# A change to a kernel

A Trainium2 kernel in Tile. Each change is traced through the code before it is run; then its result is given, and at the end why.

## The inputs

From the reference program:

~~~python
D_MODEL = 1024
BATCH = 1
SEQ = 2048
DEPTH = 1
GRID_W = 64
HEAD_DIM = 64
A_HEADS = D_MODEL // (2 * HEAD_DIM)
A_KV_HEADS = A_HEADS // 4
A_WINDOW = 128
A_BLOCK = 128
B_HEADS = D_MODEL // (2 * HEAD_DIM)
B_KH_MAX = 8
B_KW = 16
D_FF = 4 * D_MODEL
EPS = 1e-6
A_WIDTH = A_HEADS * HEAD_DIM
A_KV_WIDTH = A_KV_HEADS * HEAD_DIM
B_WIDTH = B_HEADS * HEAD_DIM
IN_WIDTH = A_WIDTH + 2 * A_KV_WIDTH + 3 * B_WIDTH + 2 * D_MODEL
kernel_name = "hybrid_window_gqa_natten_gated_encoder"
_drawn_inputs = setup_inputs
def setup_inputs(seed: int = 0) -> dict:
    key = jax.random.key(seed)
    ks = jax.random.split(key, 14)
    f32 = jnp.float32
    def nrm(k, shape, scale):
        return jax.random.normal(k, shape, f32) * scale
    return {
        "x": nrm(ks[0], (BATCH, SEQ, D_MODEL), 1.0),
        "norm_mix": 1.0 + nrm(ks[1], (DEPTH, D_MODEL), 0.02),
        "w_in": nrm(ks[2], (DEPTH, D_MODEL, IN_WIDTH), D_MODEL ** -0.5),
        "b_gate": nrm(ks[3], (DEPTH, 2 * D_MODEL), 0.01),
        "sink": nrm(ks[4], (DEPTH, A_HEADS), 0.5),
        "rpb": nrm(ks[5], (DEPTH, B_HEADS, 2 * B_KH_MAX - 1, 2 * B_KW - 1), 0.1),
        "w_proj_a": nrm(ks[6], (DEPTH, A_WIDTH, D_MODEL), A_WIDTH ** -0.5),
        "w_proj_b": nrm(ks[7], (DEPTH, B_WIDTH, D_MODEL), B_WIDTH ** -0.5),
        "w_out": nrm(ks[8], (DEPTH, D_MODEL, D_MODEL), D_MODEL ** -0.5),
        "norm_mlp": 1.0 + nrm(ks[9], (DEPTH, D_MODEL), 0.02),
        "w_up": nrm(ks[10], (DEPTH, D_MODEL, D_FF), D_MODEL ** -0.5),
        "w_down": nrm(ks[11], (DEPTH, D_FF, D_MODEL), D_FF ** -0.5),
        "norm_final": 1.0 + nrm(ks[12], (D_MODEL,), 0.02),
    }
def setup_inputs(seed=0):
    import zlib
    import numpy as np
    out = dict(_drawn_inputs(seed))
    spreads = {}
    factors = {'norm_mix': 8.0,
     'b_gate': 39.19,
     'sink': 8.0,
     'rpb': 6.998,
     'norm_mlp': 9.203,
     'norm_final': 8.252}
    for name, (base, spread) in spreads.items():
        noise = np.random.default_rng([zlib.crc32(name.encode()), seed]).standard_normal(out[name].shape)
        drawn = base * np.exp(spread * noise) if base else spread * noise
        out[name] = __import__('jax').numpy.asarray(drawn.astype(out[name].dtype))
    for name, factor in factors.items():
        out[name] = (out[name] * factor).astype(out[name].dtype)
    return out
~~~

## The kernel

This version passes the check below. Parts that the changes do not touch are left out, as marked.

~~~python
from contextlib import ExitStack, nullcontext
import concourse.bass as bass
import concourse.tile as tile
from concourse import mybir
from concourse.masks import make_identity
from concourse._compat import with_exitstack
F32 = mybir.dt.float32
F32R = mybir.dt.float32r
AF = mybir.ActivationFunctionType
ALU = mybir.AluOpType
PSUM = bass.MemoryType.PSUM
DRAM = bass.MemoryType.DRAM
D = 1024
S = 2048
HD = 64
AH = 8
BH = 8
FF = 4096
EPS = 1e-6
P = 128
KC = D // P
NB = 4
BT = 512
ROWS = 32
GW = 64
NEG = -1.0e30
O_QA, O_KA, O_VA, O_QB, O_KB, O_VB, O_GA, O_GB = 0, 512, 640, 768, 1280, 1792, 2304, 3328
B_R0 = [0, 4, 12, 20]
B_NR = [12, 16, 16, 12]
B_C0 = [0, 8, 24, 40]
B_W = [24, 32, 32, 24]
B_USE = [(0, 1), (0, 2), (0, 2), (1, 2), (1, 2), (2, 2), (2, 2), (3, 1)]
T_ROWS = 26
T_RO = 12
T_COFF = [8, 8, 8, 15]
T_W = [24, 32, 32, 24]
JT = [0, 1, 1, 2]
IT = [0, 1, 1, 2]
def bias_layout():
    off, at = {}, 0
    start = []
    for j in (0, 1, 3):
        start.append(at)
        for i in (0, 1, 3):
            off[(JT[j], IT[i])] = at - start[-1]
            at += B_NR[i] * B_W[j]
        start.append(at)
    return off, start, at
def host_constants():
# ... lines 50 to 52 left out
    dist = np.abs(q - k)
# ... lines 54 to 56 left out
    at = 0
    for j in (0, 1, 3):
        for i in (0, 1, 3):
# ... lines 60 to 66 left out
            okc = (kc[None] >= cs[:, None]) & (kc[None] < cs[:, None] + 16)
            ok = okr[:, None, :, None] & okc[None, :, None, :]
            n = B_NR[i] * B_W[j]
            mb[:, at : at + n] = np.where(ok.reshape(128, n), np.float32(0), np.float32(NEG))
            at += n
    return da, mb
@with_exitstack
def encoder_layer(ctx, tc, x, norm_mix, w_in, b_gate, sink, rpb, w_pa, w_pb, w_out,
                  norm_mlp, w_up, w_down, norm_final, dist_a, mask_b, out):
    nc = tc.nc
    V, A, G, PE, SY = nc.vector, nc.scalar, nc.gpsimd, nc.tensor, nc.sync
    def pool(name, side=None, space=None, stack=None):
        kw = {"reuse_waits": "tile"} if space is not DRAM else {}
        if side:
            kw["side"] = side
        if space:
            kw["space"] = space
        return (stack or ctx).enter_context(tc.tile_pool(name=name, bufs=1, **kw))
    def pools(stack, side, tags, name):
        return {t: pool(f"{name}_{t}", side=side, stack=stack) for t in tags}
    cp = pool("cp", side="left")
    dp = pool("dp", space=DRAM)
    n_ps = [0]
    pps = {}
    def psum(tag, bufs):
        n_ps[0] += 1
        return pps[tag].tile([P, 512], F32, tag=tag, bufs=bufs, name=f"{tag}_{n_ps[0]}")
    n_t = [0]
    def T(pl, shape, dt, tag, bufs):
        n_t[0] += 1
        pl = pl[tag] if isinstance(pl, dict) else pl
        return pl.tile(shape, dt, tag=tag, bufs=bufs, name=f"{tag}_{n_t[0]}")
    ident = cp.tile([P, P], F32, name="ident")
    make_identity(nc, ident)
    g_mix = cp.tile([P, KC], F32, name="g_mix")
    g_mlp = cp.tile([P, KC], F32, name="g_mlp")
    bg = cp.tile([P, 16], F32, name="bg")
    sink_t = cp.tile([P, AH], F32, name="sink_t")
    power = cp.tile([P, 1], F32, name="power")
    G.memset(power, -0.5)
    warm = cp.tile([P, 1], F32, name="warm")
    G.memset(warm, 1.0)
    A.activation(warm, warm, AF.Square)
    def flipped(t):
        (step, n), _ = t.ap
        return bass.AP(t.tensor, t.offset + P - 1, [[step, n], [P, 4], [-16, 8], [-1, 16]])
    def bcast(ap1d, n):
        return bass.AP(ap1d.tensor, ap1d.offset, [[0, P], [1, n]])
    qs_a = [[dp.tile([P, 8, 4, P], F32, name=f"qs_a{g}{m}") for m in range(2)] for g in range(2)]
    ks_a = [dp.tile([2, P, S // 2], F32, name=f"ks_a{m}") for m in range(2)]
    vs_a = [dp.tile([2, P, 8, P], F32, name=f"vs_a{m}") for m in range(2)]
    qs_b = [dp.tile([2, P, 4, 4, P], F32, name=f"qs_b{t}") for t in range(4)]
    ks_b = [dp.tile([2, P, S], F32, name=f"ks_b{t}") for t in range(4)]
    vs_b = [dp.tile([4 * GW, 2, 8, P], F32, name=f"vs_b{t}") for t in range(4)]
    h1d = [dp.tile([D, BT], F32, name=f"h1d{b}") for b in range(2)]
    zg = [[dp.tile([2, D, BT], F32, name=f"zg{b}")] for b in range(NB)]
    y_a = [dp.tile([256, S], F32, name=f"y_a{g}") for g in range(2)]
    y_b = [dp.tile([P, S], F32, name=f"y_b{t}") for t in range(4)]
    x2d = [dp.tile([BT, D], F32, name=f"x2d{b}") for b in range(NB)]
    tabs = [dp.tile([BH, T_ROWS * w], F32, name=f"tab{n}") for n, w in enumerate((24, 32, 24))]
    pending = []
    def put(dst, src):
        pending.append((dst, src))
    def flush(keep=0):
        while len(pending) > keep:
            A.dma_start(*pending.pop(0))
    def split_weights(raw, hl):
        A.copy(hl[:, 0], raw)
        G.tensor_tensor(out=hl[:, 1], in0=raw, in1=hl[:, 0].bitcast(F32), op=ALU.subtract)
    def slice_of(parts):
        raw = T(wp, [P, KC, P], F32, "raw", 3)
        at = 0
        for ap, n in parts:
            SY.dma_start(raw[:, at : at + n, :], ap.rearrange("(k p) f -> p k f", p=P))
            at += n
        hl = T(wp, [P, 2, KC, P], F32R, "whl", 2)
        split_weights(raw, hl)
        return hl
    def cols(w, c, n=P):
        return w[:, c : c + n]
    def mm3(ps, lh, ll, rh, rl, first, last):
        PE.matmul(ps, lh, rh, start=first, stop=False)
        PE.matmul(ps, lh, rl, start=False, stop=False)
        PE.matmul(ps, ll, rh, start=False, stop=last)
    def feature_tile(ps, hl, pages):
        hi, lo = pages
        for k in range(KC):
            mm3(ps, hl[:, 0, k, :], hl[:, 1, k, :], hi[k // 4][:, k % 4, :], lo[k // 4][:, k % 4, :],
                k == 0, k == KC - 1)
    last_dma = [None]
    def load_tile(pl, tag, bufs, rows):
        t = T(pl, [P, D], F32, tag, bufs)
        last_dma[0] = SY.dma_start(t, rows).ins
        return t
    def rstd_of(pl, t, jp=None):
        st = T(pl, [P, 4], F32, "st", 4)
        junk = T(pl if jp is None else jp, [P, 512], F32, "junk", 1)
        for n in range(2):
            A.activation(junk, t[:, n * 512 : (n + 1) * 512], AF.Square, accum_out=st[:, n : n + 1])
        r = st[:, 2 : 3]
        V.scalar_tensor_tensor(out=r, in0=st[:, 0:1], scalar=D * EPS, in1=st[:, 1:2], op0=ALU.add, op1=ALU.add)
        G.tensor_tensor(out=r, in0=r, in1=power, op=ALU.pow)
        return r
    def normalised(pl, tiles, jp=None):
        for t in tiles:
            V.tensor_scalar(t, t, rstd_of(pl, t, jp), float(D) ** 0.5, ALU.mult, ALU.mult)
    def turned(ps, tiles, k):
        for t in range(4):
            PE.transpose(ps[:, t * P : (t + 1) * P], tiles[t][:, k * P : (k + 1) * P], ident)
    def add(eng, out, a, b, op=ALU.add):
        return eng.tensor_tensor(out=out, in0=a, in1=b, op=op).ins
    def split(src, hi, lo, eng):
        A.copy(hi, src)
        eng.tensor_tensor(out=lo, in0=src, in1=hi.bitcast(F32), op=ALU.subtract)
    def mm3s(ps, lh, ll, rh, rl, first, last):
        PE.matmul(ps, lh, rh, start=first, stop=False, skip_group_check=True)
        PE.matmul(ps, lh, rl, start=False, stop=False, skip_group_check=True)
        PE.matmul(ps, ll, rh, start=False, stop=last, skip_group_check=True)
    def halves(t):
        return t[:, 0:2], t[:, 2:4]
    def ring(stack, tag, shape, dt, bufs, side="right"):
        pl = pool(f"r_{tag}", side=side, stack=stack)
        return lambda: T(pl, shape, dt, tag, bufs)
    PAGE = [P, 4, BT]
# ... lines 191 to 198 left out
    def zbank(pl, bufs=1):
        n_ps[0] += 1
        return pl.tile([P, 512], F32, tag="b", bufs=bufs, name=f"zb_{n_ps[0]}")
# ... lines 202 to 215 left out
    class Junk(dict):
        def __missing__(self, tag):
            return self
        def tile(self, *a, **k):
            return in_e()[:, 0]
    def x_tiles(pl, b, bufs):
        out = []
        for t in range(4):
            xt = T(pl, [P, D], F32, "xin", bufs)
            r = b * BT + t * P
            last_dma[0] = SY.dma_start(xt, xf[r : r + P]).ins
            out.append(xt)
        return out
    ORDER = (1, 2, 5, 6, 7, 4, 3)
    def in_weights(c, w):
        return [row_half(c, w, p) for p in range(2)]
    def in_left(ws, w):
        a11, a21 = ws[0][:, :, 0:w], ws[0][:, :, w : 2 * w]
        a12, a22 = ws[1][:, :, 0:w], ws[1][:, :, w : 2 * w]
        def parts(src, eng):
            hl = in_whl()[:, :, :, 0:w]
            split(src, hl[:, 0], hl[:, 1], eng)
            return hl
# ... lines 239 to 249 left out
            yield parts({1: a11, 2: a12, 5: s1, 6: s2, 7: a21, 4: a22, 3: a12}[n], G if n in (4, 3) else V)
    def v_parts(col, b, vt, p2, v2):
        for t in range(4):
            PE.transpose(p2[:, t * P : (t + 1) * P], vt[:, t * P : (t + 1) * P], ident)
        if col == O_VA:
            vv = v2.rearrange("p (e t z d) -> p e t z d", e=2, t=4, z=2)
            p2v = p2.rearrange("p (t e d) -> p e t d", t=4, e=2)
            dst = vs_a[b // 2].rearrange("e p c d -> p e (c d)")[:, :, b % 2 * BT : (b % 2 + 1) * BT]
            out = [(dst, v2.rearrange("p (e d) -> p e d", e=2))]
        else:
            vv = v2.rearrange("p (r e c z d) -> p r e c z d", r=2, e=2, c=2, z=2)
            p2v = p2.rearrange("p (c r e d) -> p r e c d", c=2, r=2, e=2)
            dst = vs_b[(col - O_VB) // P].rearrange("w e c d -> w e (c d)")[:, :, 2 * b * P : 2 * b * P + 2 * P]
            v4 = v2.rearrange("p (r e d) -> p r e d", r=2, e=2)
            out = [(dst[r * P : r * P + P], v4[:, r]) for r in range(2)]
        z = 3 if col == O_VA else 4
        hi, lo = (vv[(slice(None),) * z + (n,)] for n in range(2))
        A.copy(hi.bitcast(F32R), p2v)
        V.tensor_tensor(out=lo.bitcast(F32R), in0=p2v, in1=hi, op=ALU.subtract)
        return out
    def qk_parts(col, b, src, t2):
        th, tl = t2[:, 0], t2[:, 1]
        if O_QB <= col < O_KB:
            pv = src.rearrange("p (r j c) -> p j r c", r=8, j=4)
            hv, lv, hr, lr = (flipped(t) for t in (th, tl, th.bitcast(F32R), tl.bitcast(F32R)))
            A.copy(hr, pv)
            V.tensor_tensor(out=lr, in0=pv, in1=hv, op=ALU.subtract)
        else:
            scale = 1.0 if col == O_KA else 0.125
            A.activation(th.bitcast(F32R), src, AF.Copy, scale=scale)
            V.scalar_tensor_tensor(out=tl.bitcast(F32R), in0=src, scalar=scale, in1=th,
                                   op0=ALU.mult, op1=ALU.subtract)
        parts = [(e, t2[e * 64 : e * 64 + 64]) for e in range(2)]
        if col < O_KA:
            dst, h = qs_a[col // 256][b // 2], col // P % 2 * 2
            dst = dst.rearrange("(z p) i h q -> z p i h q", z=2)
            return [(dst[z, :, b % 2 * 4 : b % 2 * 4 + 4, h + e, :], t[:, z].rearrange("p (i q) -> p i q", i=4))
                    for e, t in parts for z in range(2)]
        if O_QB <= col < O_KB:
            dst = qs_b[(col - O_QB) // P]
            return [(dst[e, z * 64 : z * 64 + 64, :, b, :], t[:, z].rearrange("p (j q) -> p j q", j=4))
                    for e, t in parts for z in range(2)]
        dst, o = (ks_a[b // 2], b % 2 * BT) if col == O_KA else (ks_b[(col - O_KB) // P], b * BT)
        return [(dst[e].rearrange("(z p) t -> p z t", z=2)[:, :, o : o + BT], t) for e, t in parts]
    def is_v(col):
        return col == O_VA or O_VB <= col < O_GA
    def in_result(col, b, src, in_psum):
        if col < O_VB and col != O_VA:
            for dst, t in qk_parts(col, b, src, in_e()):
                SY.dma_start(dst, t)
            return
        if in_psum:
            t = in_e()[:, 0]
            A.copy(t, src)
            src = t
        if is_v(col):
            for dst, t in v_parts(col, b, src, zbank(tpool, 2), in_v2()):
                SY.dma_start(dst, t)
        else:
            f = (col - O_GA) // P
            SY.dma_start(zg[b][0][f // 8, (f % 8) * P : (f % 8 + 1) * P, :], src)
    def in_quad(c, w, lf, right, ybanks=ypool, zbanks=zpool):
        na = w // P
        x, y, z = [None] * 2, [None] * 2, [None] * 2
        c1, u2, c22 = [None] * 2, [None] * 2, [None] * 2
        for n in ORDER:
            hl, (rh, rl) = next(lf), right[n]
            for a in range(na):
                if n == 1:
                    x[a] = zbank(xpool[a])
                elif n == 5:
                    z[a] = zbank(zbanks[a])
                elif n == 6:
                    y[a] = zbank(ybanks[a])
                ps = {1: x, 2: x, 5: z, 3: z, 6: y, 7: y, 4: y}[n][a]
                at = slice(a * P, (a + 1) * P)
                for k in range(4):
                    mm3s(ps, hl[:, 0, k, at], hl[:, 1, k, at], rh[:, k], rl[:, k], k == 0 and n in (1, 5, 6), k == 3)
                first, second = c + a * P, c + w + a * P
                if n == 1:
                    c1[a] = in_c()
                    A.copy(c1[a], ps)
                elif n == 2:
                    in_result(first, 0, ps, True)
                elif n == 6:
                    u2[a] = in_c()
                    add(V, u2[a], ps, c1[a])
                elif n == 7:
                    c22[a] = in_c()
                    add(V, c22[a], ps, c1[a])
                    add(V, c22[a], z[a], c22[a])
                    in_result(second, 1, c22[a], False)
                elif n == 4:
                    add(V, c1[a], ps, c1[a])
                    in_result(second, 0, c1[a], False)
                elif n == 3:
                    add(V, u2[a], ps, u2[a])
                    in_result(first, 1, u2[a], False)
            yield
    def scaled(out, ps, k):
        A.activation(out, ps, AF.Copy, scale=g_mix[:, k : k + 1])
    def scaled_less(out, ps, k, t):
        V.scalar_tensor_tensor(out=out, in0=ps, scalar=g_mix[:, k : k + 1], in1=t, op0=ALU.mult, op1=ALU.subtract)
    QUADS = [(O_KA, P), (O_QA, 256), (O_QB, 256), (O_KB, 256), (O_VB, 256)]
    QUADS += [(O_GA + n * BT, 256) for n in range(4)]
    def row_half(c, w, p):
        t = kvw() if w == P else in_raw()
        SY.dma_start(t, w_in[0][p * BT : (p + 1) * BT, c : c + 2 * w].rearrange("(k p) f -> p k f", p=P))
        return t
# ... lines 359 to 365 left out
    with tc.issue_after(last_dma[0]), nc.allow_non_contiguous_dma(reason="small per-feature vectors"):
# ... lines 367 to 370 left out
    right = {n: (in_page[n](), in_page[n]()) for n in (1, 2)}
    tbanks = [(tpool, 2), (zpool[0], 1), (tpool, 2), (zpool[1], 1), (ypool[0], 1), (ypool[1], 1)]
    for k in range(KC):
        ps = zbank(*tbanks[k % 6])
# ... lines 375 to 389 left out
        right[n] = (in_page[n](), in_page[n]())
    def page_parts(n, t, eng):
        for s, h, l in zip(halves(t), *map(halves, right[n])):
            split(s, h, l, eng)
    for k in range(KC):
        ps = zbank(*tbanks[k % 6])
# ... lines 396 to 411 left out
        right[n] = (in_page[n](), in_page[n]())
# ... lines 413 to 430 left out
    def bias_tables():
        rp = rpb[0]
        for n, (w, lo_rel) in enumerate(((24, -8), (32, -8), (24, -15))):
            tb = in_e()[0:BH].rearrange("h a b -> h (a b)")[:, 0 : T_ROWS * w]
            tb3 = tb.rearrange("h (r w) -> h r w", w=w)
            G.memset(tb, 0.0)
            ncol = min(w, 15 - lo_rel + 1)
            first = 15 + lo_rel
            SY.dma_start(tb3[:, T_RO - 7 : T_RO + 8, 0:ncol], rp[:, :, first : first + ncol])
            SY.dma_start(tabs[n], tb)
    for q in range(2, len(QUADS)):
        if q == 7:
            bias_tables()
# ... lines 444 to 462 left out
    s_w = ExitStack()
    wp = pools(s_w, "right", ("raw", "whl", "z", "v2"), "w")
    s_h = ExitStack()
    hpl = [pool(f"hT{n}", side="left", stack=s_h) for n in range(4)]
    s_a = ExitStack()
    ap_ = pools(s_a, "left", ("dist", "biasa", "qa", "ka", "va", "sa", "ph", "pl", "ya", "sta"), "a")
    hp = {}
    for b in (2, 3):
        hi, lo = [], []
        for p in range(2):
            h, l = (T(hpl[2 * (b - 2) + p], PAGE, F32R, "hT", 2) for _ in range(2))
# ... lines 474 to 480 left out
        hp[b] = hi, lo
    def qk_tile(col, scale, tiled=False):
        hl = slice_of([(cols(w_in[0], col), KC)])
        yield
        for b in (2, 3):
            ps = psum("mm", 2)
            feature_tile(ps, hl, hp[b])
            out = qk_parts(col, b, ps, T(wp, [P, 2, BT], F32, "z", 2))
            for dst, t in out:
                SY.dma_start(dst, t)
            yield
    def v_tile(col):
        hl = slice_of([(cols(w_in[0], col), KC)])
        yield
        for b in (2, 3):
            ps = psum("mm", 2)
            feature_tile(ps, hl, hp[b])
            vt = T(wp, [P, 2, BT], F32, "z", 2)[:, 0]
            A.copy(vt, ps)
            out = v_parts(col, b, vt, psum("mm", 2), T(wp, [P, 1024], F32, "v2", 1))
            for dst, t in out:
                SY.dma_start(dst, t)
            yield
    dist = T(ap_, [P, 384], F32, "dist", 1)
    SY.dma_start(dist, dist_a)
    bias_a = [None] * 2
    def make_bias_a(g):
        t = T(ap_, [P, 4, 384], F32, "biasa", 2)
        for h in range(4):
            G.tensor_scalar(t[:, h], dist, 2.0 ** -(4 * g + h + 1), 1.0, ALU.mult, ALU.mult)
        bias_a[g] = t
    done, began = [], []
    def attn_a(g, i):
        c0, c1 = (1 if i == 0 else 0), (2 if i == 15 else 3)
        lo, hi = c0 * P, c1 * P
        n = hi - lo
        base = (i - 1) * P
        q = T(ap_, [P, 4, P], F32R, "qa", 3)
        began.append(SY.dma_start(q.bitcast(F32), qs_a[g][i // 8][:, i % 8]).ins)
        ka = T(ap_, [P, 2, 384], F32R, "ka", 3)
        half = S // 2
        cuts = [lo] + [c for c in (half - base,) if lo < c < hi] + [hi]
        pieces = [(a, c, (base + a) // half, (base + a) % half) for a, c in zip(cuts, cuts[1:])]
        for a, c, m, o in pieces:
            SY.dma_start(ka[:, 0, a:c].bitcast(F32), ks_a[m][g, :, o : o + c - a])
            SY.dma_start(ka[0:64, 1, a:c].bitcast(F32), ks_a[m][g, 64:128, o : o + c - a])
            SY.dma_start(ka[64:128, 1, a:c].bitcast(F32), ks_a[m][g, 0:64, o : o + c - a])
        v = T(ap_, [P, 3, P], F32R, "va", 4)
        for a, c, m, o in pieces:
            SY.dma_start(v[:, a // P : c // P, :].bitcast(F32),
                         vs_a[m][g, :, o // P : (o + c - a) // P, :])
        s = T(ap_, [P, 4, 384], F32, "sa", 4)
        st = T(ap_, [P, 5, 4], F32, "sta", 6)
        mx, nm, sm, es, ri = (st[:, k, :] for k in range(5))
        for h in range(4):
            ps = psum("s", 3)
            PE.matmul(ps[:, :n], q[:, h, :], ka[:, 0, lo:hi], start=True, stop=False)
            PE.matmul(ps[:, :n], q[:, h, :], ka[:, 1, lo:hi], start=False, stop=True)
            V.tensor_tensor_reduce(out=s[:, h, lo:hi], in0=ps[:, :n], in1=bias_a[g][:, h, lo:hi], scale=1.0,
                                   scalar=sink_t[:, 4 * g + h : 4 * g + h + 1], op0=ALU.add, op1=ALU.max,
                                   accum_out=mx[:, h : h + 1])
        V.tensor_scalar(nm, mx, -1.0, None, ALU.mult)
        V.tensor_tensor(out=es, in0=sink_t[:, 4 * g : 4 * g + 4], in1=nm, op=ALU.add)
        A.activation(es, es, AF.Exp)
        for h in range(4):
            A.activation(s[:, h, lo:hi], s[:, h, lo:hi], AF.Exp, bias=nm[:, h : h + 1], accum_out=sm[:, h : h + 1])
        V.tensor_tensor(out=sm, in0=sm, in1=es, op=ALU.add)
        V.reciprocal(ri, sm)
        for h in range(4):
            G.tensor_scalar(s[:, h, lo:hi], s[:, h, lo:hi], ri[:, h : h + 1], 1.0, ALU.mult, ALU.mult)
        yield
        po = psum("av", 1)
        for c in range(c0, c1):
            pt = psum("pt", 2)
            for h in range(4):
                PE.transpose(pt[:, h * P : (h + 1) * P], s[:, h, c * P : (c + 1) * P], ident)
            ph = T(ap_, [P, 512], F32R, "ph", 3)
            pl = T(ap_, [P, 512], F32R, "pl", 3)
            A.copy(ph, pt)
            V.tensor_tensor(out=pl, in0=pt, in1=ph.bitcast(F32), op=ALU.subtract)
            PE.matmul(po, v[:, c, :], ph, start=c == c0, stop=False)
            last = PE.matmul(po, v[:, c, :], pl, start=False, stop=c == c1 - 1).ins
        done.append(last)
        t = T(ap_, [64, 512], F32, "ya", 2)
        A.copy(t, po[64:128, :])
        V.tensor_tensor(out=t, in0=po[0:64, :], in1=t, op=ALU.add)
        flush()
        put(y_a[g].rearrange("(h d) t -> d h t", d=64)[:, :, i * P : (i + 1) * P],
            t.rearrange("d (h q) -> d h q", h=4))
    def chain(gens):
        now = None
        for g in gens:
            next(g)
            if now is not None:
                yield from now
            now = g
        yield from now
    def drive(units, live, last, ahead=2):
        for u in units:
            next(u)
            live.append(u)
            if len(live) > ahead:
                next(live.pop(0), None)
        while last and live:
            next(live.pop(0), None)
    def paced(filler, pieces, total, lag):
        for n in pieces:
            at = n * 32 // total - lag
            with tc.issue_after(done[at]) if at >= 0 else nullcontext():
                next(filler, None)
    def gate_tile(f, blocks):
        hl = slice_of([(cols(w_in[0], O_GA + f * P), KC)])
        yield
        for b in blocks:
            ps = psum("mm", 2)
            feature_tile(ps, hl, hp[b])
            z = T(wp, [P, 2, BT], F32, "z", 2)[:, 0]
            A.copy(z, ps)
            A.dma_start(zg[b][0][f // 8, (f % 8) * P : (f % 8 + 1) * P, :], z)
            yield
    dense = [qk_tile(O_KA, 1.0), v_tile(O_VA)]
    dense += [qk_tile(O_QA + t * P, 0.125) for t in range(4)]
    for t in range(4):
        dense.append(qk_tile(O_KB + t * P, 0.125))
        dense.append(qk_tile(O_QB + t * P, 1.0, tiled=True))
        dense.append(v_tile(O_VB + t * P))
    fill = chain(dense + [gate_tile(f, (2, 3)) for f in range(16)])
    for g in range(2):
        make_bias_a(g)
    live = []
    drive((attn_a(g, i) for g in range(2) for i in range(7)), live, False)
    paced(fill, range(12), 24, 3)
    flush()
    drive((attn_a(g, i) for g in range(2) for i in range(7, 16)), live, True)
    paced(fill, range(12, 24), 24, 3)
    del done[:]
    flush()
    s_a.close()
    s_b = ExitStack()
    bp = pools(s_b, "right", ("masks", "biasb1", "kb0", "qb", "biasb0", "kb1"), "b")
    bp.update(pools(s_b, "left", ("vb", "sb", "phb", "plb", "yb", "stb"), "b"))
    boff, bstart, btotal = bias_layout()
    masks = T(bp, [P, btotal], F32, "masks", 1)
    with tc.issue_after(began[20]):
        SY.dma_start(masks, mask_b)
    jstart = {0: bstart[0], 1: bstart[2], 2: bstart[4]}
    jlen = {0: bstart[1] - bstart[0], 1: bstart[3] - bstart[2], 2: bstart[5] - bstart[4]}
    n_bias = [0]
    def make_bias_b(h, jt):
        j = (0, 1, 3)[jt]
        w = B_W[j]
        n_bias[0] += 1
        t = T(bp, [P, 1280], F32, f"biasb{n_bias[0] % 2}", 2)
        for i in (0, 1, 3):
            n = B_NR[i] * w
            o = boff[(jt, IT[i])]
            first = h * T_ROWS * w + (B_R0[i] - 8 * i - 7 + T_RO) * w + (B_C0[j] - 16 * j - 15 + T_COFF[j])
            src = bass.AP(tabs[jt].tensor, tabs[jt].offset + first, [[w, 8], [1, 16], [1, n]])
            with tc.issue_after(began[20]):
                SY.dma_start(t[:, o : o + n], src)
        G.tensor_tensor(out=t[:, : jlen[jt]], in0=t[:, : jlen[jt]],
                        in1=masks[:, jstart[jt] : jstart[jt] + jlen[jt]], op=ALU.add)
        return t
    def load_k(h):
        k = T(bp, [P, S], F32R, f"kb{h % 2}", 1)
        SY.dma_start(k.bitcast(F32), ks_b[h // 2][h % 2])
        return k
    def attn_b(h, j, k, bias):
        e, t = h % 2, h // 2
        w, jt = B_W[j], JT[j]
        kp = 4 * w
        q = T(bp, [P, 2, 4, P], F32R, "qb", 3)
        qv = qs_b[t][e, :, j]
        SY.dma_start(q[:, 0].bitcast(F32), qv)
        SY.dma_start(q[0:64, 1].bitcast(F32), qv[64:128])
        SY.dma_start(q[64:128, 1].bitcast(F32), qv[0:64])
        yield
        v = T(bp, [P, 8, P], F32R, "vb", 3)
        for r in range(4):
            SY.dma_start(v[r * w : (r + 1) * w].bitcast(F32), vs_b[t][r * GW + B_C0[j] : r * GW + B_C0[j] + w, e])
        st = T(bp, [P, 4, 4], F32, "stb", 6)
        mx, nm, sm, ri = (st[:, n, :] for n in range(4))
        kv = k.rearrange("p (r c) -> p r c", c=GW)
        s = []
        for i in range(4):
            n = B_NR[i] * w
            ps = psum("s", 3)
            for z in range(2):
                PE.matmul(ps[:, :n], q[:, z, i, :], kv[:, B_R0[i] : B_R0[i] + B_NR[i], B_C0[j] : B_C0[j] + w],
                          start=z == 0, stop=z == 1)
            o = boff[(jt, IT[i])]
            si = T(bp, [P, 512], F32, "sb", 12)
            V.tensor_tensor_reduce(out=si[:, :n], in0=ps[:, :n], in1=bias[:, o : o + n], scale=1.0, scalar=-3.0e38,
                                   op0=ALU.add, op1=ALU.max, accum_out=mx[:, i : i + 1])
            s.append(si)
        V.tensor_scalar(nm, mx, -1.0, None, ALU.mult)
        for i in range(4):
            n = B_NR[i] * w
            A.activation(s[i][:, :n], s[i][:, :n], AF.Exp, bias=nm[:, i : i + 1], accum_out=sm[:, i : i + 1])
        V.reciprocal(ri, sm)
        for i in range(4):
            n = B_NR[i] * w
            G.tensor_scalar(s[i][:, :n], s[i][:, :n], ri[:, i : i + 1], 1.0, ALU.mult, ALU.mult)
        yield
        flush()
        po = psum("av", 1)
        first = True
        for pair in range(4):
            pt = psum("pt", 2)
            at, pieces = 0, []
            for c in (2 * pair, 2 * pair + 1):
                i0, ni = B_USE[c]
                for i in range(i0, i0 + ni):
                    rr = (4 * c - B_R0[i]) * w
                    PE.transpose(pt[:kp, at + (i - i0) * P : at + (i - i0 + 1) * P], s[i][:, rr : rr + kp], ident)
                pieces.append((c, i0, ni, at))
                at += ni * P
            ph = T(bp, [P, 512], F32R, "phb", 3)
            pl = T(bp, [P, 512], F32R, "plb", 3)
            A.copy(ph[:kp, :at], pt[:kp, :at])
            V.tensor_tensor(out=pl[:kp, :at], in0=pt[:kp, :at], in1=ph[:kp, :at].bitcast(F32), op=ALU.subtract)
# ... lines 702 to 712 left out
        V.tensor_tensor(out=y, in0=po[0:64, :], in1=y, op=ALU.add)
        put(y_b[t].rearrange("(e d) (i j t) -> e d i j t", e=2, i=4, j=4)[e, :, :, j, :],
            y.rearrange("d (i t) -> d i t", i=4))
    def all_b():
        for h in range(BH):
            k = load_k(h)
            for j in range(4):
                if j != 2:
                    bias = make_bias_b(h, JT[j])
                u = attn_b(h, j, k, bias)
                next(u)
                yield u
    def ahead_of(units, n):
        ready = []
        for u in units:
            ready.append(u)
            if len(ready) > n:
                yield ready.pop(0)
        yield from ready
    units = ahead_of(all_b(), 1)
    drive((next(units) for _ in range(15)), live, False)
    paced(fill, range(22), 44, 4)
    flush()
    drive(units, live, True)
    flush()
    s_b.close()
    s_pg = ExitStack()
    p4 = pools(s_pg, "right", ("page", "yraw", "z"), "m")
    def load_y(b):
        yh, yl = [], []
        for n in range(2):
            h = T(p4, [P, 4, BT], F32R, "page", 4)
            l = T(p4, [P, 4, BT], F32R, "page", 4)
            for c in range(4):
                raw = T(p4, [P, BT], F32, "yraw", 6)
                src = (y_a[c // 2][(c % 2) * P : (c % 2 + 1) * P] if n == 0 else y_b[c])[:, b * BT : (b + 1) * BT]
                SY.dma_start(raw, src)
                hc, lc = h[:, c], l[:, c]
                if n == 1:
                    raw = flipped(raw)
                    hc, lc = (t.rearrange("p (r j c) -> p j r c", r=8, j=4) for t in (hc, lc))
                A.copy(hc, raw)
                V.tensor_tensor(out=lc, in0=raw, in1=hc.bitcast(F32), op=ALU.subtract)
            yh.append(h)
            yl.append(l)
        return yh, yl
    first_y = load_y(0)
    paced(fill, range(22, 44), 44, 4)
    s_h.close()
    h2d = [dp.tile([D, BT], F32, name=f"h2d{b}") for b in range(NB)]
    s_wo = ExitStack()
    pwo = pool("pwo", side="left", stack=s_wo)
    ph2 = pool("ph2", side="left", stack=s_wo)
    p4x = pools(s_wo, "left", ("xr", "junk", "st", "mh", "ml"), "m")
    wo = []
    def load_wo(n):
        rv = T(p4x, [P, D], F32, "xr", 4)
        SY.dma_start(rv, w_out[0][n * P : (n + 1) * P, :])
        hl = T(pwo, [P, 2, D], F32R, "wo", 8)
        A.copy(hl[:, 0], rv)
        V.tensor_tensor(out=hl[:, 1], in0=rv, in1=hl[:, 0].bitcast(F32), op=ALU.subtract)
        wo.append(hl)
    def x2_tiles(pl, tag, bufs, b):
        return [load_tile(pl, tag, bufs, x2d[b][t * P : (t + 1) * P]) for t in range(4)]
    pms = []
    n_b = [0]
    def bank():
        n_b[0] += 1
        return pms[(n_b[0] - 1) % 8].tile([P, 512], F32, tag="b", bufs=1, name=f"b_{n_b[0]}")
    ats = [None] + [[dp.tile([P, 2, BT], F32, name=f"at{n}_{k}") for k in range(16)] for n in range(1, 8)]
    s_up = ExitStack()
    up_page, up_rings = {}, {}
    def up_homes(*tags):
        made = {}
        for t in tags:
            shape, dt, bufs = {"raw": (PAGE, F32, 5), "whla": ([P, 2, 4, 256], F32R, 1), "whlb": ([P, 2, 4, 256], F32R, 2),
                               "S": ([P, 4, 256], F32, 2), "rb": (PAGE, F32, 1), "chunk": ([P, BT], F32, 4),
                               "c": ([P, BT], F32, 11)}.get(t, (PAGE, F32R, 2))
            made[t] = ring(s_up, f"u{t}", shape, dt, bufs)
            if t[:2] == "bh":
                up_page[int(t[2])] = made[t]
        up_rings.update(made)
    n_whl = [0]
    def up_whl():
        n_whl[0] += 1
        return (up_rings["whla"] if n_whl[0] % 3 == 1 else up_rings["whlb"])()
    def up_weights(q):
        ws = []
        for p in range(2):
            w = up_rings["raw"]()
            SY.dma_start(w, w_up[0][p * BT : (p + 1) * BT, q * BT : (q + 1) * BT].rearrange("(k p) f -> p k f", p=P))
            ws.append(w)
        return ws
    def up_left(ws):
        a11, a21 = ws[0][:, :, 0:256], ws[0][:, :, 256:512]
        a12, a22 = ws[1][:, :, 0:256], ws[1][:, :, 256:512]
        out = {}
        def parts(src, eng):
            hl = up_whl()
            split(src, hl[:, 0], hl[:, 1], eng)
            return hl
# ... lines 814 to 827 left out
    h2s_d = {n: dp.tile([BT, BT], F32, name=f"h2sum{n}") for n in (5, 6, 7, 4)}
    def ahead(k):
        b = {}
        for j, p in ((0, 0), (1, 0), (1, 1), (0, 1)):
            b[p, j] = up_rings["chunk"]()
            SY.dma_start(b[p, j], h2d[2 + j][p * BT + k * P : p * BT + (k + 1) * P, :])
        t1, t3, t2, t4 = b[0, 0], b[0, 1], b[1, 1], b[1, 0]
        for n, out, x, y in ((5, t1, t3, t1), (7, t3, t2, t3), (6, t2, t2, t1), (4, t4, t4, t2)):
            yield
            add(V, out, x, y, ALU.subtract)
            SY.dma_start(h2s_d[n][k * P : (k + 1) * P, :], out)
    def up_right(m):
        right = {}
        def block(b, j, p):
            SY.dma_start(b, h2d[2 * m + j][p * BT : (p + 1) * BT, :].rearrange("(k p) t -> p k t", p=P))
            return b
        def parts(n, src):
            hi, lo = up_page[n](), up_page[n]()
            for s, h, l, e in zip(halves(src), halves(hi), halves(lo), (V, G if m and n in (4, 3) else V)):
                split(s, h, l, e)
            right[n] = (hi, lo)
        def less(out, a, c):
            for o, x, y in zip(halves(out), halves(a), halves(c)):
                add(V, o, x, y, ALU.subtract)
        def made(n):
            b = up_rings["raw"]()
            SY.dma_start(b, h2s_d[n].rearrange("(k p) t -> p k t", p=P))
            return b
# ... lines 856 to 882 left out
        parts(3, b22)
    def squared(c, src=None):
        A.activation(c, c if src is None else src, AF.Relu)
        A.activation(c, c, AF.Square)
    def up_quad(m, q, lf, right, spread):
        x, y, z = [None] * 2, [None] * 2, [None] * 2
        c1, u2, c11, c22 = [None] * 2, [None] * 2, [None] * 2, [None] * 2
        def keep(n, a, c):
            SY.dma_start(ats[n][2 * q + a][:, m], c)
# ... lines 892 to 943 left out
    def up_start():
        up_homes("raw", "whla", "whlb", "bh1", "bh5", "S")
        rights = up_right(0)
        next(rights)
        started.extend((rights, up_left(up_weights(0))))
    for b in range(NB):
# ... lines 950 to 987 left out
        flush()
        normalised(p4x, tiles)
        for k in range(KC):
            ps = psum("av", 1) if b < NB - 1 else psum("s", 3)
            for t in range(4):
                PE.transpose(ps[:, t * P : (t + 1) * P], tiles[t][:, k * P : (k + 1) * P], ident)
            ht = T(ph2, [P, BT], F32, "h2s", 2)
            A.activation(ht, ps, AF.Copy, scale=g_mlp[:, k : k + 1])
# ... lines 996 to 1004 left out
        right = next(rights)
# ... lines 1006 to 1032 left out
    rows = [ring(s_dn, tag, [P, BT], F32, 8) for tag in "XYZW"]
    X, Y, Z, W = ([r() for _ in range(8)] for r in rows)
    SY.dma_start(gf, bcast(norm_final, D))
    G.tensor_scalar(gf, gf, float(D) ** 0.5, 1.0, ALU.mult, ALU.mult)
    def left(n, k, part=None):
        raw, hl = da(), dah()
        use = slice(0, 2) if part is None else slice(part, part + 1)
        SY.dma_start(raw[:, use], ats[n][k][:, use])
        split(raw[:, use], hl[:, 0, use], hl[:, 1, use], V)
        return hl
    def w_block(k, p, j):
        f = 4 * (k // 2) + 2 * p + k % 2
        w = dw()
        SY.dma_start(w, w_down[0][f * P : (f + 1) * P, j * BT : (j + 1) * BT])
        return w
    t2 = [None] * 16
    def make_t2(k):
        b11, b12, b22 = w_block(k, 0, 0), w_block(k, 0, 1), w_block(k, 1, 1)
        t2[k] = t2_()
        add(V, b12, b22, b12, ALU.subtract)
        add(V, t2[k], b12, b11)
    def right_raw(n, k):
        if n == 6:
            return t2[k]
        w = w_block(k, *{1: (0, 0), 2: (1, 0), 7: (0, 0), 5: (1, 1), 3: (1, 1), 4: (1, 0)}[n])
        if n not in (7, 5, 4):
            return w
        t = dt()
        add(V, t, *((t2[k], w) if n == 7 else (w, t2[k])), ALU.subtract)
        return t
    def right_(n, k):
        hl = dwh()
        split(right_raw(n, k), hl[:, 0], hl[:, 1], V)
        return hl
    def row_of(i, t):
        return (t // 4) * 1024 + i * BT + (t % 4) * P
    def add_x2(c, i, j, t):
        r = row_of(i, t)
        xt = x2_()
        SY.dma_start(xt, x2d[r // BT][r % BT : r % BT + P, j * BT : (j + 1) * BT])
        add(V, c, c, xt)
    sums = {}
    def squares(c, i, j, t):
        if (i, t) not in sums:
            sums[i, t] = st_()
        junk = junk_()
        A.activation(junk, c, AF.Square, accum_out=sums[i, t][:, j : j + 1])
    def finish(c, i, t):
        st = sums[i, t]
        r = st[:, 2 : 3]
        V.scalar_tensor_tensor(out=r, in0=st[:, 0:1], scalar=D * EPS, in1=st[:, 1:2], op0=ALU.add, op1=ALU.add)
        G.tensor_tensor(out=r, in0=r, in1=power, op=ALU.pow)
        o = out[0, row_of(i, t) : row_of(i, t) + P]
        late, early = 1 - i, i
        V.scalar_tensor_tensor(out=c[late], in0=c[late], scalar=r, in1=gf[:, late * BT : (late + 1) * BT],
                               op0=ALU.mult, op1=ALU.mult)
        A.activation(c[early], c[early], AF.Copy, scale=r)
        for j in range(2):
            SY.dma_start(o[:, j * BT : (j + 1) * BT], c[j])
    def early(c, i, t):
        j = i
        squares(c, i, j, t)
        add(V, c, c, gf[:, j * BT : (j + 1) * BT], ALU.mult)
# ... lines 1096 to 1128 left out
            def products(t, k):
                at = slice((t % 4) * P, (t % 4 + 1) * P)
                mm3s(banks[t], lf[:, 0, t // 4, at], lf[:, 1, t // 4, at], rt[:, 0], rt[:, 1], k == 0, k == 15)
# ... lines 1132 to 1155 left out
_INS = ["x", "norm_mix", "w_in", "b_gate", "sink", "rpb", "w_proj_a", "w_proj_b", "w_out",
        "norm_mlp", "w_up", "w_down", "norm_final"]
_OUTS = [((1, 2048, 1024), "float32")]
def kernel(**inputs):
# ... lines 1160 to 1168 left out
    for name, a in named:
        arrays[f"in_{name}_dram"] = a
        args.append(nc.dram_tensor(f"in_{name}_dram", a.shape, _mybir.dt.from_np(a.dtype), kind="ExternalInput").ap())
    for i, (shape, dtype) in enumerate(_OUTS):
        dt = _mybir.dt.from_np(_np.dtype(dtype))
        args.append(nc.dram_tensor(f"out_{i}_dram", shape, dt, kind="ExternalOutput").ap())
# ... lines 1175 to 1177 left out
    got = tuple(r.results[0][f"out_{i}_dram"] for i in range(len(_OUTS)))
    return got[0]
~~~

## The check

Each version is built for the chip and then run in the instruction-level simulator with its race detector on. The run must end, and the outputs must be finite and agree with the reference within bounds. A version can fail by a data race, a semaphore race, a deadlock, NaN or inf, wrong values, a read of memory that it has not written, or a refusal by the build. The simulator fills memory that was never written with NaN and refuses most reads of bytes that still belong to an earlier tile. Tile gives a tile its slot at its first write; tiles of one tag take their slots in the order in which the code first writes them, while other ready work may be reordered; a deadlock over slots is found when the kernel is built. The race detector takes semaphore waits and drains, with what follows from them, as order. Queue order serves between TensorE's matmuls and transposes, except in the row-tile case below; on another engine it does not order a compute instruction's write after an earlier compute instruction's read, whatever the distance. It also counts as data races, when nothing orders them, two engines on one PSUM bank and 32-partition quadrant, reads included; two matmuls from different row tiles of one tiling mode into one bank and quadrant; and two Pool instructions in which different Q7 cores both read or both write the same 16 partitions, the cores being counted from each operand's start partition. A wait on an engine's compute instruction covers its earlier compute instructions. Most reads of SBUF or PSUM bytes last written under another tensor's name are refused, padding included.

## Change 1, to the kernel above

~~~diff
--- before.py
+++ after.py
@@ -67,6 +67,7 @@
             okc = (kc[None] >= cs[:, None]) & (kc[None] < cs[:, None] + 16)
             ok = okr[:, None, :, None] & okc[None, :, None, :]
             n = B_NR[i] * B_W[j]
+            ok = ok.reshape(128, B_NR[i] // 4, 4, B_W[j]).transpose(0, 1, 3, 2)
             mb[:, at : at + n] = np.where(ok.reshape(128, n), np.float32(0), np.float32(NEG))
             at += n
     return da, mb
@@ -117,7 +118,7 @@
     vs_a = [dp.tile([2, P, 8, P], F32, name=f"vs_a{m}") for m in range(2)]
     qs_b = [dp.tile([2, P, 4, 4, P], F32, name=f"qs_b{t}") for t in range(4)]
     ks_b = [dp.tile([2, P, S], F32, name=f"ks_b{t}") for t in range(4)]
-    vs_b = [dp.tile([4 * GW, 2, 8, P], F32, name=f"vs_b{t}") for t in range(4)]
+    vs_b = [dp.tile([4 * GW, 4, 512], F32, name=f"vs_b{t}") for t in range(4)]
     h1d = [dp.tile([D, BT], F32, name=f"h1d{b}") for b in range(2)]
     zg = [[dp.tile([2, D, BT], F32, name=f"zg{b}")] for b in range(NB)]
     y_a = [dp.tile([256, S], F32, name=f"y_a{g}") for g in range(2)]
@@ -259,9 +260,8 @@
         else:
             vv = v2.rearrange("p (r e c z d) -> p r e c z d", r=2, e=2, c=2, z=2)
             p2v = p2.rearrange("p (c r e d) -> p r e c d", c=2, r=2, e=2)
-            dst = vs_b[(col - O_VB) // P].rearrange("w e c d -> w e (c d)")[:, :, 2 * b * P : 2 * b * P + 2 * P]
-            v4 = v2.rearrange("p (r e d) -> p r e d", r=2, e=2)
-            out = [(dst[r * P : r * P + P], v4[:, r]) for r in range(2)]
+            dst = vs_b[(col - O_VB) // P].rearrange("(x r s) b f -> x r s b f", r=2, s=2)
+            out = [(dst[:, :, i, b], v2[i * GW : (i + 1) * GW].rearrange("p (r f) -> p r f", r=2)) for i in range(2)]
         z = 3 if col == O_VA else 4
         hi, lo = (vv[(slice(None),) * z + (n,)] for n in range(2))
         A.copy(hi.bitcast(F32R), p2v)
@@ -269,9 +269,14 @@
         return out
     def qk_parts(col, b, src, t2):
         th, tl = t2[:, 0], t2[:, 1]
-        if O_QB <= col < O_KB:
-            pv = src.rearrange("p (r j c) -> p j r c", r=8, j=4)
-            hv, lv, hr, lr = (flipped(t) for t in (th, tl, th.bitcast(F32R), tl.bitcast(F32R)))
+        if O_QB <= col < O_VB:
+            if col < O_KB:
+                pv = src.rearrange("p (r j c) -> p j r c", r=8, j=4)
+                hv, hr, lr = (flipped(t) for t in (th, th.bitcast(F32R), tl.bitcast(F32R)))
+            else:
+                pv = src.rearrange("p (q r x) -> p q r x", q=2, r=4)
+                hv, hr, lr = (t.rearrange("p (q x r) -> p q r x", q=2, r=4)
+                              for t in (th, th.bitcast(F32R), tl.bitcast(F32R)))
             A.copy(hr, pv)
             V.tensor_tensor(out=lr, in0=pv, in1=hv, op=ALU.subtract)
         else:
@@ -437,6 +442,7 @@
             ncol = min(w, 15 - lo_rel + 1)
             first = 15 + lo_rel
             SY.dma_start(tb3[:, T_RO - 7 : T_RO + 8, 0:ncol], rp[:, :, first : first + ncol])
+            G.tensor_scalar(tb, tb, 8.0, 1.0, ALU.mult, ALU.mult)
             SY.dma_start(tabs[n], tb)
     for q in range(2, len(QUADS)):
         if q == 7:
@@ -465,7 +471,7 @@
     s_h = ExitStack()
     hpl = [pool(f"hT{n}", side="left", stack=s_h) for n in range(4)]
     s_a = ExitStack()
-    ap_ = pools(s_a, "left", ("dist", "biasa", "qa", "ka", "va", "sa", "ph", "pl", "ya", "sta"), "a")
+    ap_ = pools(s_a, "left", ("biasa1", "ka1", "va1", "sa", "ph", "pl", "ya", "sta", "qa", "ka0", "va0", "biasa0", "dist"), "a")
     hp = {}
     for b in (2, 3):
         hi, lo = [], []
@@ -505,11 +511,19 @@
     SY.dma_start(dist, dist_a)
     bias_a = [None] * 2
     def make_bias_a(g):
-        t = T(ap_, [P, 4, 384], F32, "biasa", 2)
+        t = T(ap_, [P, 4, 384], F32, f"biasa{g}", 1)
         for h in range(4):
             G.tensor_scalar(t[:, h], dist, 2.0 ** -(4 * g + h + 1), 1.0, ALU.mult, ALU.mult)
         bias_a[g] = t
     done, began = [], []
+    kas = [T(ap_, [P, 2, S], F32R, f"ka{g}", 1) for g in range(2)]
+    vas = [T(ap_, [P, 16, P], F32R, f"va{g}", 1) for g in range(2)]
+    def load_kv(g, m):
+        k, kd = kas[g][:, :, m * (S // 2) : (m + 1) * (S // 2)], ks_a[m][g]
+        SY.dma_start(k[:, 0].bitcast(F32), kd)
+        SY.dma_start(k[0:64, 1].bitcast(F32), kd[64:128])
+        SY.dma_start(k[64:128, 1].bitcast(F32), kd[0:64])
+        SY.dma_start(vas[g][:, 8 * m : 8 * m + 8].bitcast(F32), vs_a[m][g])
     def attn_a(g, i):
         c0, c1 = (1 if i == 0 else 0), (2 if i == 15 else 3)
         lo, hi = c0 * P, c1 * P
@@ -517,25 +531,14 @@
         base = (i - 1) * P
         q = T(ap_, [P, 4, P], F32R, "qa", 3)
         began.append(SY.dma_start(q.bitcast(F32), qs_a[g][i // 8][:, i % 8]).ins)
-        ka = T(ap_, [P, 2, 384], F32R, "ka", 3)
-        half = S // 2
-        cuts = [lo] + [c for c in (half - base,) if lo < c < hi] + [hi]
-        pieces = [(a, c, (base + a) // half, (base + a) % half) for a, c in zip(cuts, cuts[1:])]
-        for a, c, m, o in pieces:
-            SY.dma_start(ka[:, 0, a:c].bitcast(F32), ks_a[m][g, :, o : o + c - a])
-            SY.dma_start(ka[0:64, 1, a:c].bitcast(F32), ks_a[m][g, 64:128, o : o + c - a])
-            SY.dma_start(ka[64:128, 1, a:c].bitcast(F32), ks_a[m][g, 0:64, o : o + c - a])
-        v = T(ap_, [P, 3, P], F32R, "va", 4)
-        for a, c, m, o in pieces:
-            SY.dma_start(v[:, a // P : c // P, :].bitcast(F32),
-                         vs_a[m][g, :, o // P : (o + c - a) // P, :])
+        ka, v = kas[g], vas[g]
         s = T(ap_, [P, 4, 384], F32, "sa", 4)
         st = T(ap_, [P, 5, 4], F32, "sta", 6)
         mx, nm, sm, es, ri = (st[:, k, :] for k in range(5))
         for h in range(4):
             ps = psum("s", 3)
-            PE.matmul(ps[:, :n], q[:, h, :], ka[:, 0, lo:hi], start=True, stop=False)
-            PE.matmul(ps[:, :n], q[:, h, :], ka[:, 1, lo:hi], start=False, stop=True)
+            PE.matmul(ps[:, :n], q[:, h, :], ka[:, 0, base + lo : base + hi], start=True, stop=False)
+            PE.matmul(ps[:, :n], q[:, h, :], ka[:, 1, base + lo : base + hi], start=False, stop=True)
             V.tensor_tensor_reduce(out=s[:, h, lo:hi], in0=ps[:, :n], in1=bias_a[g][:, h, lo:hi], scale=1.0,
                                    scalar=sink_t[:, 4 * g + h : 4 * g + h + 1], op0=ALU.add, op1=ALU.max,
                                    accum_out=mx[:, h : h + 1])
@@ -558,8 +561,8 @@
             pl = T(ap_, [P, 512], F32R, "pl", 3)
             A.copy(ph, pt)
             V.tensor_tensor(out=pl, in0=pt, in1=ph.bitcast(F32), op=ALU.subtract)
-            PE.matmul(po, v[:, c, :], ph, start=c == c0, stop=False)
-            last = PE.matmul(po, v[:, c, :], pl, start=False, stop=c == c1 - 1).ins
+            PE.matmul(po, v[:, i - 1 + c, :], ph, start=c == c0, stop=False)
+            last = PE.matmul(po, v[:, i - 1 + c, :], pl, start=False, stop=c == c1 - 1).ins
         done.append(last)
         t = T(ap_, [64, 512], F32, "ya", 2)
         A.copy(t, po[64:128, :])
@@ -608,75 +611,81 @@
     for g in range(2):
         make_bias_a(g)
     live = []
+    for g in range(2):
+        load_kv(g, 0)
     drive((attn_a(g, i) for g in range(2) for i in range(7)), live, False)
     paced(fill, range(12), 24, 3)
     flush()
+    for g in range(2):
+        load_kv(g, 1)
     drive((attn_a(g, i) for g in range(2) for i in range(7, 16)), live, True)
     paced(fill, range(12, 24), 24, 3)
     del done[:]
     flush()
     s_a.close()
     s_b = ExitStack()
-    bp = pools(s_b, "right", ("masks", "biasb1", "kb0", "qb", "biasb0", "kb1"), "b")
+    bp = pools(s_b, "right", ("masks", "braw", "biass", "biasl", "kb0", "qb", "kb1"), "b")
     bp.update(pools(s_b, "left", ("vb", "sb", "phb", "plb", "yb", "stb"), "b"))
     boff, bstart, btotal = bias_layout()
     masks = T(bp, [P, btotal], F32, "masks", 1)
     with tc.issue_after(began[20]):
         SY.dma_start(masks, mask_b)
     jstart = {0: bstart[0], 1: bstart[2], 2: bstart[4]}
-    jlen = {0: bstart[1] - bstart[0], 1: bstart[3] - bstart[2], 2: bstart[5] - bstart[4]}
-    n_bias = [0]
     def make_bias_b(h, jt):
         j = (0, 1, 3)[jt]
         w = B_W[j]
-        n_bias[0] += 1
-        t = T(bp, [P, 1280], F32, f"biasb{n_bias[0] % 2}", 2)
+        t = T(bp, [P, 40 * w], F32, "biasl" if jt == 1 else "biass", 1 if jt == 1 else 2)
+        raw = T(bp, [P, 512], F32, "braw", 1)[:, : 16 * w]
+        first = h * T_ROWS * w + (T_RO - 11) * w + (B_C0[j] - 16 * j - 15 + T_COFF[j])
+        src = bass.AP(tabs[jt].tensor, tabs[jt].offset + first, [[w, 8], [1, 16], [1, 16 * w]])
+        with tc.issue_after(began[20]):
+            SY.dma_start(raw, src)
         for i in (0, 1, 3):
             n = B_NR[i] * w
             o = boff[(jt, IT[i])]
-            first = h * T_ROWS * w + (B_R0[i] - 8 * i - 7 + T_RO) * w + (B_C0[j] - 16 * j - 15 + T_COFF[j])
-            src = bass.AP(tabs[jt].tensor, tabs[jt].offset + first, [[w, 8], [1, 16], [1, n]])
-            with tc.issue_after(began[20]):
-                SY.dma_start(t[:, o : o + n], src)
-        G.tensor_tensor(out=t[:, : jlen[jt]], in0=t[:, : jlen[jt]],
-                        in1=masks[:, jstart[jt] : jstart[jt] + jlen[jt]], op=ALU.add)
+            at = (B_R0[i] - 8 * i + 4) * w
+            out, mask, rows = t[:, o : o + n], masks[:, jstart[jt] + o : jstart[jt] + o + n], raw[:, at : at + n]
+            G.tensor_tensor(out=out.rearrange("p (q x r) -> p q x r", x=w, r=4),
+                            in0=rows.rearrange("p (q r x) -> p q x r", x=w, r=4),
+                            in1=mask.rearrange("p (q x r) -> p q x r", x=w, r=4), op=ALU.add)
         return t
     def load_k(h):
-        k = T(bp, [P, S], F32R, f"kb{h % 2}", 1)
-        SY.dma_start(k.bitcast(F32), ks_b[h // 2][h % 2])
+        k = T(bp, [P, 2, S], F32R, f"kb{h % 2}", 1)
+        kd = ks_b[h // 2][h % 2]
+        SY.dma_start(k[:, 0].bitcast(F32), kd)
+        SY.dma_start(k[0:64, 1].bitcast(F32), kd[64:128])
+        SY.dma_start(k[64:128, 1].bitcast(F32), kd[0:64])
         return k
     def attn_b(h, j, k, bias):
         e, t = h % 2, h // 2
         w, jt = B_W[j], JT[j]
         kp = 4 * w
-        q = T(bp, [P, 2, 4, P], F32R, "qb", 3)
-        qv = qs_b[t][e, :, j]
-        SY.dma_start(q[:, 0].bitcast(F32), qv)
-        SY.dma_start(q[0:64, 1].bitcast(F32), qv[64:128])
-        SY.dma_start(q[64:128, 1].bitcast(F32), qv[0:64])
+        q = T(bp, [P, 4, P], F32R, "qb", 3)
+        SY.dma_start(q.bitcast(F32), qs_b[t][e, :, j])
         yield
         v = T(bp, [P, 8, P], F32R, "vb", 3)
-        for r in range(4):
-            SY.dma_start(v[r * w : (r + 1) * w].bitcast(F32), vs_b[t][r * GW + B_C0[j] : r * GW + B_C0[j] + w, e])
+        SY.dma_start(v[: 4 * w].rearrange("p (b c) d -> p b (c d)", b=4).bitcast(F32),
+                     vs_b[t][4 * B_C0[j] : 4 * (B_C0[j] + w), :, e * 256 : e * 256 + 256])
         st = T(bp, [P, 4, 4], F32, "stb", 6)
         mx, nm, sm, ri = (st[:, n, :] for n in range(4))
-        kv = k.rearrange("p (r c) -> p r c", c=GW)
+        kv = k.rearrange("p z (q f) -> p z q f", q=8)
         s = []
         for i in range(4):
             n = B_NR[i] * w
             ps = psum("s", 3)
             for z in range(2):
-                PE.matmul(ps[:, :n], q[:, z, i, :], kv[:, B_R0[i] : B_R0[i] + B_NR[i], B_C0[j] : B_C0[j] + w],
+                PE.matmul(ps[:, :n], q[:, i, :],
+                          kv[:, z, B_R0[i] // 4 : (B_R0[i] + B_NR[i]) // 4, 4 * B_C0[j] : 4 * (B_C0[j] + w)],
                           start=z == 0, stop=z == 1)
             o = boff[(jt, IT[i])]
             si = T(bp, [P, 512], F32, "sb", 12)
             V.tensor_tensor_reduce(out=si[:, :n], in0=ps[:, :n], in1=bias[:, o : o + n], scale=1.0, scalar=-3.0e38,
                                    op0=ALU.add, op1=ALU.max, accum_out=mx[:, i : i + 1])
             s.append(si)
-        V.tensor_scalar(nm, mx, -1.0, None, ALU.mult)
+        V.tensor_scalar(nm, mx, -0.125, None, ALU.mult)
         for i in range(4):
             n = B_NR[i] * w
-            A.activation(s[i][:, :n], s[i][:, :n], AF.Exp, bias=nm[:, i : i + 1], accum_out=sm[:, i : i + 1])
+            A.activation(s[i][:, :n], s[i][:, :n], AF.Exp, bias=nm[:, i : i + 1], scale=0.125, accum_out=sm[:, i : i + 1])
         V.reciprocal(ri, sm)
         for i in range(4):
             n = B_NR[i] * w
@@ -731,7 +740,7 @@
         yield from ready
     units = ahead_of(all_b(), 1)
     drive((next(units) for _ in range(15)), live, False)
-    paced(fill, range(22), 44, 4)
+    paced(fill, range(20), 40, 4)
     flush()
     drive(units, live, True)
     flush()
@@ -757,7 +766,7 @@
             yl.append(l)
         return yh, yl
     first_y = load_y(0)
-    paced(fill, range(22, 44), 44, 4)
+    paced(fill, range(20, 44), 40, 4)
     s_h.close()
     h2d = [dp.tile([D, BT], F32, name=f"h2d{b}") for b in range(NB)]
     s_wo = ExitStack()
@@ -988,7 +997,7 @@
         flush()
         normalised(p4x, tiles)
         for k in range(KC):
-            ps = psum("av", 1) if b < NB - 1 else psum("s", 3)
+            ps = psum("av", 1) if b < NB - 1 or k % 3 == 0 else psum("pt", 2)
             for t in range(4):
                 PE.transpose(ps[:, t * P : (t + 1) * P], tiles[t][:, k * P : (k + 1) * P], ident)
             ht = T(ph2, [P, BT], F32, "h2s", 2)
~~~

### Trace

1. The hunks, in order.
- `host_constants`: mask columns become (q, x, r) per block.
- `vs_b`: [256, 2, 8, 128] becomes [256, 4, 512].
- `v_parts`: new destination and source views for V of B.
- `qk_parts`: K of B is written permuted and no longer takes 0.125.
- `bias_tables`: a Pool multiply by 8 before the store.
- `ap_` pools: new order; `biasa`, `ka`, `va` become one pool per g.
- `kas`, `vas`, `load_kv`: whole-sequence K and V replace per-unit loads in `attn_a`.
- `drive` sites: `load_kv(g, 0)` and `load_kv(g, 1)` are added.
- `bp` pools: `braw`, `biass`, `biasl`; `kb` doubles, `qb` halves.
- `make_bias_b`, `load_k`, `attn_b`: one raw load, permuted add, swapped K copy, single Q copy, Exp with scale 0.125.
- `paced`: 22 of 44 becomes 20 of 40, and the rest runs to 43.
- Last hunk: the last block's transposes use `av` and `pt` instead of `s`.

2. K of B. A block of 512 tokens is 8 rows of 64. `pv = src.rearrange("p (q r x) -> p q r x", q=2, r=4)` maps token q·256+r·64+x, and the output view "(q x r)" stores it at q·256+x·4+r. The tuple is three long and unpacked to `hv, hr, lr` in both branches. `ks_b` keeps offset b·512, so S becomes 8 groups of 256. `kv[:, z, B_R0[i] // 4 : ..., 4 * B_C0[j] : 4 * (B_C0[j] + w)]`: for i=0 the groups are 0..3 and n=12w; i=1, 1..5; i=2, 3..7; i=3, 5..8. All starts and counts divide by 4. For j=3 the columns run 160..256, inside the group. N is at most 512, one bank.

3. Does dropping the second Q copy lose a product? Old: Q (hi;lo) and (lo;hi) against K (hi;lo). New: Q (hi;lo) against K (hi;lo) and (lo;hi), from `k[0:64, 1]` ← `kd[64:128]` and the reverse. The four products are the same.

4. Scale. K of B had 0.125 from the else branch; now scores are 8 times larger. The table is multiplied by 8, `nm` is -0.125·mx, and Exp uses `scale=0.125`. The Trainium skill's ScalarE page gives func(scale·in + bias), so the exponent is 0.125·(s − mx). A mask of -1e30 still becomes zero. `tabs` is read only in `make_bias_b`. `tb` is fully memset before the multiply, so the Pool reads no unwritten byte; all three steps are on one tile, which gives the waits.

5. V of B. In `p2`, partition i·64+x and chunk t=2c+r hold row 4c+2r+i. `v2` is (r e c z d). `dst[:, :, i, b]` addresses row x·4+r·2+i, with f=(e c z d) of 512; the source `v2[i * GW : (i + 1) * GW]` has the same [64, 2, 512]. The read takes rows 4·C0 to 4·(C0+w) and columns e·256..+256, into v index 2b+c. Partition is 4(x−C0)+r. The probability chunk `s[i][:, rr : rr + kp]` with rr=(4c−B_R0[i])·w is one q group in the same x·4+r order. The value product itself is left out, but printed V indices and transposes agree. All 256 rows are written: x 64, r 2, i 2, for b=0,1 in the first phase and 2,3 in the filler.

6. Bias. `first` uses T_RO−11=1 row and `at` adds B_R0−8i+4: the sum is the old T_RO+B_R0−8i−7. `at` is 4w for i=0 (ends 16w), 0 for i=1 (ends 16w), 0 for i=3 (ends 12w). At h=0 the starts are 24−7, 32−15, 24−8, positive; the last element is 24w+coff+14 within a head's 26w. Output (q x r), raw (q r x) read as q x r, and the mask transposed (0,1,3,2) match. Three free dims, start partition 0, SBUF only: Pool can take it. The three outputs cover 12w+16w+12w=40w, so nothing unwritten is read.

7. Could bias slots cycle? Units are generated one ahead. `biass` has 2: h0j0, h0j3, then h1j0 takes h0j0's, whose scores came at pull 0, while h1j0 is built at pull 3. h1j3 is built at pull 6, after h0j3's scores at pull 3. `biasl` for h1 is built at pull 4; its last reader, h0j2, ran at pull 2. `braw` is consumed by the adds just after its load. No cycle.

8. `attn_a`. i=0: base −128, lo 128, columns 0..256, V chunks 0,1. i=6: 640..1024, exactly the first half. i=7: 768..1152, after `load_kv(g, 1)`. i=15: 1792..2048, V 14,15. Are `ks_a[1]` and `vs_a[1]` written before that load? Twelve filler pieces are six tiles of two blocks: KA, VA and four QA. They are.

9. Pool overlap. `masks`, `braw` and the bias pools now reach the top of the left side, where `dist`, `biasa0`, `va0`, `ka0` lie. They are issued after `began[20]`, which is g=0, i=13, while i=14 and 15 still need `biasa0`. Could the SY queue put a waiting `braw` load before those Q loads? The first write depends on the release, and the release on all readers, so it is placed after them; `issue_after` only adds a lower bound. Closed.

10. Space. A phase, left: 6144+16384+8192+24576+6144+6144+4096+576+6144+16384+8192+6144+1536 = 110656, `hT` 65536, right `wp` 12288+16384+8192+4096 = 40960: 217152 plus under 1 KiB of printed `cp`. The old B phase: right 40960+12800+10240+8192+12288+10240+8192=102912; left 65536+12288+24576+6144+6144+384, or 115072 without the unprinted `yb`: 217984. That passed, above 208 KiB (212992), so the scratch is evidently not all reserved. The A phase is below it.

11. New B phase, right: 40960+12800+2048+7680+5120+16384+6144+16384=107520, 4608 more. Left with `yb` as two slots of 2048, like `ya`: 119168. Total 226688, plus `cp` about 736: 227424 against 229376 (224 KiB). It fits by about 1.9 KiB if no scratch is held; `yb` and the setup in `kernel` are left out, so a risk stays.

12. `paced`. The first call's top index is 19·32//40−4=11; 15 units with two held give 13 finished. The second's top is 43·32//40−4=30 of 32. Filler yields: 34 tiles × 2 = 68 = 24+20+24. Heads 4..7 need 12 of the 20 pieces, traced before h=4 is generated, because 15 pulls build units 0..15, heads 0..3.

13. Last hunk: k=0,3,6 use `av`, the others `pt` with 2, its own count elsewhere. Whether those pools are open at the last block is not printed. Each bank's transposes are followed by a ScalarE copy, with Tile's waits.

14. Weighing: layout, scale, order and slots agree at every printed use. The riskiest new access is the permuted K and V meeting in the value product, closed by `4 * B_C0[j] : 4 * (B_C0[j] + w)` on both. The remaining doubt is a refusal over space in the B phase, with the unprinted pool lifetime second. The forecast is a pass.

Verdict before the run: it passes the check (chance of passing: 79 in 100).

### Result

The version passed the check.

## Why change 1 passed

A near version was refused by the build:

~~~text
AssertionError: matmul: the stationary operand (lhsT) lowers to [[1024, 128], [1, 32], [64, 4]], which must be a [K, M] pattern with exactly one free dimension (got 3 dims including the partition dim); slice or rearrange lhsT so its free dims merge (the compiler back end: "RHS AP can only have one free dimension")
  line 460, in encoder_layer: for _ in in_quad(*QUADS[q], iter(lf), right):
  line 336, in in_quad: in_result(first, 0, ps, True)
  line 309, in in_result: for dst, t in v_parts(col, b, src, zbank(tpool, 2), in_v2()):
  line 256, in v_parts: PE.transpose(p2[:, t * P : (t + 1) * P], at, ident)
~~~

From that version to this one (the hunks that bear on the fault; 7 others are left out):

~~~diff
--- before.py
+++ after.py
@@ -251,8 +252,5 @@
     def v_parts(col, b, vt, p2, v2):
         for t in range(4):
-            at = vt[:, t * P : (t + 1) * P]
-            if col != O_VA:
-                at = vt.rearrange("p (c r h x) -> p c h x r", c=2, r=4, h=2)[:, t // 2, t % 2]
-            PE.transpose(p2[:, t * P : (t + 1) * P], at, ident)
+            PE.transpose(p2[:, t * P : (t + 1) * P], vt[:, t * P : (t + 1) * P], ident)
         if col == O_VA:
             vv = v2.rearrange("p (e t z d) -> p e t z d", e=2, t=4, z=2)
@@ -263,7 +261,6 @@
             vv = v2.rearrange("p (r e c z d) -> p r e c z d", r=2, e=2, c=2, z=2)
             p2v = p2.rearrange("p (c r e d) -> p r e c d", c=2, r=2, e=2)
-            dst = vs_b[(col - O_VB) // P].rearrange("w e c d -> w e (c d)")[:, :, 2 * b * P : 2 * b * P + 2 * P]
-            v4 = v2.rearrange("p (r e d) -> p r e d", r=2, e=2)
-            out = [(dst[r * P : r * P + P], v4[:, r]) for r in range(2)]
+            dst = vs_b[(col - O_VB) // P].rearrange("(x r s) b f -> x r s b f", r=2, s=2)
+            out = [(dst[:, :, i, b], v2[i * GW : (i + 1) * GW].rearrange("p (r f) -> p r f", r=2)) for i in range(2)]
         z = 3 if col == O_VA else 4
         hi, lo = (vv[(slice(None),) * z + (n,)] for n in range(2))
@@ -273,7 +270,12 @@
     def qk_parts(col, b, src, t2):
         th, tl = t2[:, 0], t2[:, 1]
-        if O_QB <= col < O_KB:
-            pv = src.rearrange("p (r j c) -> p j r c", r=8, j=4)
-            hv, lv, hr, lr = (flipped(t) for t in (th, tl, th.bitcast(F32R), tl.bitcast(F32R)))
+        if O_QB <= col < O_VB:
+            if col < O_KB:
+                pv = src.rearrange("p (r j c) -> p j r c", r=8, j=4)
+                hv, hr, lr = (flipped(t) for t in (th, th.bitcast(F32R), tl.bitcast(F32R)))
+            else:
+                pv = src.rearrange("p (q r x) -> p q r x", q=2, r=4)
+                hv, hr, lr = (t.rearrange("p (q x r) -> p q r x", q=2, r=4)
+                              for t in (th, th.bitcast(F32R), tl.bitcast(F32R)))
             A.copy(hr, pv)
             V.tensor_tensor(out=lr, in0=pv, in1=hv, op=ALU.subtract)
@@ -695,5 +702,5 @@
                 for i in range(i0, i0 + ni):
                     rr = (4 * c - B_R0[i]) * w
-                    PE.transpose(pt[:kp, at + (i - i0) * P : at + (i - i0 + 1) * P], s[i][:, rr : rr + kp].rearrange("p (r x) -> p x r", r=4), ident)
+                    PE.transpose(pt[:kp, at + (i - i0) * P : at + (i - i0 + 1) * P], s[i][:, rr : rr + kp], ident)
                 pieces.append((c, i0, ni, at))
                 at += ni * P
~~~

The new row order needs each 4-row group of keys and values stored as x·4+r. It could most easily have broken where that permutation meets the TensorE. The near version put it in the transposed operand: `vt.rearrange("p (c r h x) -> p c h x r", ...)` gives 32 steps of 1 and 4 steps of 64. The build refused it as `[[1024, 128], [1, 32], [64, 4]]`, because lhsT must be "a [K, M] pattern with exactly one free dimension". The rule comes from the message, whose traceback names `PE.transpose` in `v_parts`. The near version's `s[i][:, rr : rr + kp].rearrange("p (r x) -> p x r", r=4)` has the same shape and would likely be refused next (not run).

This version hands the transposes plain slices, `vt[:, t * P : (t + 1) * P]` and `s[i][:, rr : rr + kp]`, as the passing kernel did. The order is made elsewhere: V rows by the DMA destination `"(x r s) b f -> x r s b f"`, K by the output view `"p (q x r) -> p q r x"` in `qk_parts`, the bias by the Pool add in `make_bias_b`, the mask by `transpose(0, 1, 3, 2)`. The scores therefore come out already in (q, x, r) order, so `rr` starts one contiguous group of 4w columns.

On a chip. No chip run of this version is shown, and a pass in the simulator leaves that open.

The trace in hindsight. The forecast was right. Steps 2, 5 and 6 decided it by matching K, V and bias order. The trace never tested the one-free-dimension rule on the transposes; step 5 says only that "printed V indices and transposes agree", which is about order. The pass settles the space doubt of step 11 (227424 of 229376 bytes, recounted, with `yb` assumed at 4096) and the pool-lifetime doubt of step 13. Step 5 leaned on the left-out value product, step 11 on the unprinted `yb`, step 13 on unprinted lifetimes.

To carry over. When a change permutes data that TensorE transposes, check that the operand taken as lhsT still merges to one free dimension; here the permutation sits in copies, adds and DMA views instead.
